# A change to a kernel

A Trainium2 kernel in raw Bass. Each change is traced through the code before it is run; then its result is given, and at the end why.

## The inputs

From the reference program:

~~~python
D_MODEL = 1024
BATCH = 1
SEQ = 256
DEPTH = 2
DEC_BATCH = 8
DEC_SEQ = 4
PAST_LEN = 1024
PAGE_SIZE = 128
N_MIXERS = 2
N_RET_LAYERS = (DEPTH + 1) // 2
N_MOBA_LAYERS = DEPTH // 2
RET_HEADS = 4
RET_DK = 256
RET_DV = 512
RET_CHUNK = 128
RET_QK = RET_HEADS * RET_DK
RET_V = RET_HEADS * RET_DV
MOBA_HEADS = 8
MOBA_DH = 128
MOBA_W = MOBA_HEADS * MOBA_DH
MOBA_BLOCK = 256
MOBA_TOPK = 3
MOBA_QBLK = 16
EPS = 1e-6
NEG = -1e30
kernel_name = "retnet_moba_hybrid_step"
_drawn_inputs = setup_inputs
def setup_inputs(seed: int = 0) -> dict:
    key = jax.random.key(seed)
    ks = jax.random.split(key, 20)
    n_pages = PAST_LEN // PAGE_SIZE
    used = DEC_BATCH * n_pages
    n_pool = used + max(1, used // 4)
    f32 = jnp.float32
    D = D_MODEL
    nrm = lambda k, shape, s: jax.random.normal(k, shape, f32) * s
    page_table = jax.random.permutation(ks[0], n_pool)[:used].reshape(DEC_BATCH, n_pages).astype(jnp.int32)
    return {
        "x_prompt": nrm(ks[1], (BATCH, SEQ, D), 1.0),
        "x_sample": nrm(ks[2], (DEC_BATCH, DEC_SEQ, D), 1.0),
        "c_prompt": nrm(ks[3], (BATCH, D), 1.0),
        "c_sample": nrm(ks[4], (DEC_BATCH, D), 1.0),
        "state_ret": nrm(ks[5], (N_RET_LAYERS, DEC_BATCH, RET_HEADS, RET_DK, RET_DV), 0.1),
        "cache_k": nrm(ks[6], (N_MOBA_LAYERS, n_pool, PAGE_SIZE, MOBA_HEADS, MOBA_DH), 1.0),
        "cache_v": nrm(ks[7], (N_MOBA_LAYERS, n_pool, PAGE_SIZE, MOBA_HEADS, MOBA_DH), 1.0),
        "page_table": page_table,
        "norm_g": 1.0 + nrm(ks[8], (DEPTH, D), 0.02),
        "w_ada": nrm(ks[9], (DEPTH, D, 3 * D), 0.5 * D ** -0.5),
        "b_ada": nrm(ks[10], (DEPTH, 3 * D), 0.02),
        "w_ret_in": nrm(ks[11], (N_RET_LAYERS, D, 2 * RET_QK + 2 * RET_V), D ** -0.5),
        "ret_gn_g": 1.0 + nrm(ks[12], (N_RET_LAYERS, RET_HEADS, RET_DV), 0.02),
        "w_ret_out": nrm(ks[13], (N_RET_LAYERS, RET_V, D), RET_V ** -0.5),
        "w_moba_in": nrm(ks[14], (N_MOBA_LAYERS, D, 4 * MOBA_W), D ** -0.5),
        "moba_q_g": 1.0 + nrm(ks[15], (N_MOBA_LAYERS, MOBA_DH), 0.02),
        "moba_k_g": 1.0 + nrm(ks[16], (N_MOBA_LAYERS, MOBA_DH), 0.02),
        "w_moba_out": nrm(ks[17], (N_MOBA_LAYERS, MOBA_W, D), MOBA_W ** -0.5),
    }
def setup_inputs(seed=0):
    import zlib
    import numpy as np
    out = dict(_drawn_inputs(seed))
    spreads = {}
    factors = {}
    for name, (base, spread) in spreads.items():
        noise = np.random.default_rng([zlib.crc32(name.encode()), seed]).standard_normal(out[name].shape)
        drawn = base * np.exp(spread * noise) if base else spread * noise
        out[name] = __import__('jax').numpy.asarray(drawn.astype(out[name].dtype))
    for name, factor in factors.items():
        out[name] = (out[name] * factor).astype(out[name].dtype)
    return out
~~~

## The kernel

This version passes the check below. Parts that the changes do not touch are left out, as marked.

~~~python
from contextlib import ExitStack
import numpy as np
import concourse.bass as bass
from concourse import mybir
F32 = mybir.dt.float32
F32R = mybir.dt.float32r
I32 = mybir.dt.int32
ALU = mybir.AluOpType
ACT = mybir.ActivationFunctionType
AX_X = mybir.AxisListType.X
P = 128
D = 1024
KT = D // P
CH = 512
NP = 256
NS = 8
TS = 4
ROWS = NP + NS * TS
RH, DK, DV = 4, 256, 512
MH, DH = 8, 128
PAGES = 8
PAST = PAGES * P
EPS = 1e-6
NEG = -1e30
# ... lines 25 to 33 stand in the diff
        out[name] = (at, n)
        at += n
# ... lines 36 to 80 left out
SPLIT = [("ret", h, b) for h in range(RH) for b in range(3)] + [("moba", c, 0) for c in range(6)]
LOW_BY = {u: "vector" if u[0] == "ret" and u[2] else "gpsimd" for u in SPLIT}
LOW_LAG = 2
def stream_units():
    units = [("ada", 0, c) for c in ADA_FIRST]
    for h in range(RH):
# ... lines 87 to 96 stand in the diff
        if s == NS - 1:
            units.append(("mout", 0, 0))
        units += [("v", s, 0), ("v", s, 1)]
        if s == G_AFTER:
            units.append(("moba", 7, 0))
    units.append(("mout", 1, 0))
    return units
def bank_plan():
    plan, count, turn = {}, [0] * 8, {"pair": 0, "misc": 0}
    def use(label, bank):
        plan[label] = (bank, count[bank])
        count[bank] += 1
# ... lines 109 to 116 left out
    def project(tag):
        use(("part",) + tag, 4)
        pair(("row",) + tag + (0,), ("row",) + tag + (1,))
        use(("row",) + tag + (2,), 5)
    def ada(layer, chunks):
        for c in chunks:
            use(("part", "ada", layer, c), 4)
            pair(("mod", layer, c, 0), ("mod", layer, c, 1))
# ... lines 125 to 132 left out
    def new(h, s):
        misc(("new", h, s, 0))
        misc(("new", h, s, 1))
    for h in range(RH):
# ... lines 137 to 148 left out
        for layer, c in ADA_AT.get(h, ()):
            ada(layer, (c,))
# ... lines 151 to 153 left out
        use(("part", "o", h), 4)
        pair(("row", "o", h, 0), ("row", "o", h, 1))
# ... lines 156 to 173 stand in the diff
            misc(("pT", which, n, 0))
            misc(("pT", which, n, 1))
    for c in range(6):
        use(("part", "moba", c), 4)
        pair(("row", "moba", c, 0), ("row", "moba", c, 1))
        if c >= 4:
            turn_rows(c - 4)
        use(("row", "moba", c, 2), 5)
# ... lines 182 to 199 stand in the diff
            prompt_values(s + 1)
        if s:
            use(("pY", s - 1), 3)
        if s == NS - 1:
            use(("pY", s), 3)
            pair(("row", "mout", 0, 0), ("row", "mout", 0, 1))
# ... lines 206 to 212 stand in the diff
    use(("OT", NS - 1), 5)
    for c in range(2):
        use(("part", "mout", c), 4)
        use(("row", "mout", c, 2), 5)
    return plan
def build(nc, t):
    units = stream_units()
# ... lines 220 to 227 left out
    with ExitStack() as ctx:
        def sem(name):
            return ctx.enter_context(nc.semaphore(name))
# ... lines 231 to 234 left out
        consts = sb("consts", [P, cwidth])
        X = sb("x_rows", [P, 3, D])
        mod_at = -(-nc.sbuf_base // 32) * 32
        mod = sb("modulation", [P, 3, 2, D])
        hT_at = -(-nc.sbuf_base // 32) * 32
        hT = sb("h_turned", [P, KT, ROWS])
# ... lines 241 to 243 left out
        part = sb("partial", [P, CH])
# ... lines 245 to 271 left out
        L0, _ = place(spec0)
# ... lines 273 to 275 left out
        h_high = rounded("h_high", (KT, ROWS), hT_at)
# ... lines 277 to 279 left out
        h_low = [rounded("h_low_0", (KT, NP), mod_at + 4 * 4 * D),
                 rounded("h_low_1", (KT, NP), in_arena(spec1, "G") + 4 * D)]
        L1, end1 = place(spec1)
        h_rows = arena[:, 0:3 * D].rearrange("p (a b) -> p a b", a=3)
# ... lines 284 to 290 left out
        py = [L1["py"], norm_b[:, 512:768].rearrange("p (a b) -> p a b", a=2)]
# ... lines 292 to 296 left out
        bank = [ctx.enter_context(nc.psum_tensor(f"bank{b}", [P, CH], F32)) for b in range(8)]
# ... lines 298 to 301 left out
        ident = const("ident")
        SUMSQ, ROOT, RSTD, MEANVAR, SD, RSD = 0, 3, 6, 10, 16, 19
        MS, MSD, RMS4, BN = 24, 28, 32, 36
        PNEG, PSUM, PRS = 42, 44, 46
        DEN, RDEN, PICK, LOW, TOPT, TIE, PEN, BMAX, MAXB, BIAS, SUMS, DENS = 48, 49, 50, 52, 53, 54, 58, 62, 66, 68, 74, 80
        def st(at, n=1):
            return stat[:, at:at + n]
        landed = [sem(f"landed{i}") for i in range(RING)]
        full = [sem(f"bank_full{b}") for b in range(8)]
        free = [sem(f"bank_read{b}") for b in range(8)]
# ... lines 312 to 318 stand in the diff
        sumsq, root, dve_step, h_ready = sem("sumsq"), sem("root"), sem("dve_step"), sem("h_ready")
        kM_ready, silu_ready, gate_ready, sT_ready = (
            sem(n) for n in ("kM_ready", "silu_ready", "gate_ready", "sT_ready"))
        state_new = sem("state_new")
        state_out = [sem(f"state_out{i}") for i in range(2 * RH)]
        var_ready, sd_ready, y_ready, x_done = (sem(n) for n in ("var_ready", "sd_ready", "y_ready", "x_done"))
        sq_ready, ms_ready, msd_ready, qk_rows = (sem(n) for n in ("sq_ready", "ms_ready", "msd_ready", "qk_rows"))
        yTs_ready = sem("yTs_ready")
        h_high_ready, high_ready, high_used = sem("h_high_ready"), sem("high_ready"), sem("high_used")
        low_ready = {e: sem("low_ready_" + e) for e in ("vector", "gpsimd")}
        h_joined = sem("h_joined")
        v_half_used = sem("v_half_used")
        qb_ready, qd_ready, kt_ready, new_k_ready = (
            sem(n) for n in ("qb_ready", "qd_ready", "kt_ready", "new_k_ready"))
        bias_ready, P_ready, px_ready, pP_ready, pr_ready, py_ready = (
            sem(n) for n in ("bias_ready", "P_ready", "px_ready", "pP_ready", "pr_ready", "py_ready"))
        prompt_state_out, k_out, rows_out = sem("prompt_state_out"), sem("k_out"), sem("rows_out")
        def wait_full(eng, label):
            b, n = plan[label]
            eng.wait_ge(full[b], n + 1)
            return bank[b]
        def wait_read(eng, label):
            b, n = plan[label]
            eng.wait_ge(free[b], n + 1)
# ... lines 343 to 368 left out
        def _(sp):
            def released(n):
# ... lines 371 to 373 left out
                elif kind == "ret":
                    wait_full(sp, ("row", "ret", a, b, 1))
                elif kind == "rout" and b == 0:
                    sp.wait_ge(half_used, a + 1)
                elif kind in ("rout", "moba"):
                    wait_full(sp, ("row", kind, a, 1))
                elif kind == "state":
                    for s in range(4 * b, 4 * b + 4):
                        sp.wait_ge(state_new, NS * a + s + 1)
                        sp.dma_start(t["state_sample"][0, s, a].rearrange("(k p) v -> p k v", p=P),
                                     state_slot(a, s)).then_inc(state_out[2 * a + b], 16)
                    sp.wait_ge(state_out[2 * a + b], 64)
                elif kind == "k":
                    sp.wait_ge(kt_ready, 8 * a + 4 * b + 4)
                elif kind == "v" and b == 0:
                    sp.wait_ge(v_half_used, a + 1)
                elif kind == "v":
                    wait_full(sp, ("PV", a))
            xs = t["x_sample"].rearrange("b s d -> (b s) d")
# ... lines 393 to 403 stand in the diff
                    sp.dma_start(norm_b[:, :], t["norm_g"][0:1, :].partition_broadcast(P)).then_inc(norm_in[0], 16)
# ... lines 405 to 407 left out
                w = slot.rearrange("p (k n) -> p k n", k=KT)
                if kind == "ada":
                    src = t["w_ada"][a].rearrange("(k p) n -> p k n", p=P)
                    sp.dma_start(w, src[:, :, b * CH:(b + 1) * CH]).then_inc(got, 16)
                elif kind == "ret":
                    src = t["w_ret_in"][0].rearrange("(k p) n -> p k n", p=P)
                    if b == 0:
                        sp.dma_start(w[:, :, 0:DK], src[:, :, a * DK:(a + 1) * DK]).then_inc(got, 16)
                        at = RH * DK + a * DK
                        sp.dma_start(w[:, :, DK:2 * DK], src[:, :, at:at + DK]).then_inc(got, 16)
                    else:
                        at = 2 * RH * DK + (b - 1) * RH * DV + a * DV
                        sp.dma_start(w, src[:, :, at:at + DV]).then_inc(got, 16)
# ... lines 421 to 448 left out
        def _(pe):
# ... lines 450 to 457 left out
            def add_groups(tag):
                label = ("row",) + tag + (2,)
# ... lines 460 to 469 stand in the diff
                        label = ("part",) + tag if n == 2 else ("row",) + tag + (n,)
                        if half == 0:
                            outs[n] = open_bank(label)
                        o = outs[n]
                        for k in range(KT):
                            kk = half * KT + k
                            if n == 2:
                                g = 32 * (k % 4)
# ... lines 478 to 487 stand in the diff
                            last.then_inc(half_used, 1)
                add_groups(tag)
            def project_parts(tag, unit, extra=()):
                n, m = split_at(unit)
                layer = int(unit[0] == "moba")
                xs = [[part_[:, :, i * P:(i + 1) * P] for i in range(2)] for part_ in (h_high, h_low[layer])]
                high, low = w_high[layer], w_low[:, unit_at[unit] % RING]
                w = wait_unit(pe, unit).rearrange("p (k n) -> p k n", k=KT)
                o = open_bank(("part",) + tag)
                for k in range(KT):
                    g = 32 * (k % 4)
                    last = pe.matmul(o[g:g + 32, :], hT[:, k, NP:ROWS], w[:, k, :], start=k < 4, stop=k >= 4)
                sealed(last, ("part",) + tag)
                o = [open_bank(("row",) + tag + (i,)) for i in range(2)]
                extra = list(extra)
                for k in range(KT + LOW_LAG):
# ... lines 504 to 513 left out
                    extra = extra[2:]
                    if k >= LOW_LAG:
                        kk = k - LOW_LAG
                        pe.wait_ge(low_ready[LOW_BY[unit]], KT * m + kk + 1)
                        for i in range(2):
                            last = pe.matmul(o[i][:, :], xs[0][i][:, kk, :], low[:, kk, :], start=False,
# ... lines 520 to 525 left out
            def ada(layer, chunks):
                for c in chunks:
                    label = ("part", "ada", layer, c)
                    w = wait_unit(pe, ("ada", layer, c)).rearrange("p (k n) -> p k n", k=KT)
                    o = open_bank(label)
                    one = 6 * layer + c
                    pe.matmul(o[0:32, :], ident[:, one:one + 1].broadcast_to([P, 32]), bias_ada[:, :],
                              start=True, stop=False)
                    for k in range(KT):
                        g = 32 * (k % 4)
                        last = pe.matmul(o[g:g + 32, :], cT[:, k, :], w[:, k, :], start=0 < k < 4, stop=k >= 4)
                    sealed(last, label)
                    for n, pick in ((0, "pick_prompt"), (1, "pick_seq")):
                        o = open_bank(("mod", layer, c, n))
                        wait_read(pe, label)
                        sealed(pe.matmul(o[:, :], const(pick), part[:, :], start=True, stop=True),
                               ("mod", layer, c, n))
            def turn(label, srcs):
                o = open_bank(label)
                for i, src in enumerate(srcs):
                    last = pe.transpose(o[:, i * P:(i + 1) * P], src, ident)
# ... lines 547 to 556 left out
            def turn_y(h):
                for n in range(3):
                    pe.wait_ge(y_ready, 3 * h + n + 1)
                    turn(("yT", h, n), [L0["y"][:, n, k * P:(k + 1) * P] for k in range(4)])
# ... lines 561 to 571 left out
            def new(h, s, j):
                def product():
                    if s == 0 and j == 0:
                        pe.wait_ge(kM_ready, h + 1)
                        pe.wait_ge(v_parts, 2 * h + 2)
                    o = open_bank(("new", h, s, j))
                    sealed(pe.matmul(o[:, :], kM[:, s, j * P:(j + 1) * P], vmix[:, :], start=True, stop=True),
                           ("new", h, s, j))
                return product
            for h in range(RH):
# ... lines 582 to 593 left out
                for n in range(3):
                    wait_read(pe, ("qkT", h, n))
                    m = P if n < 2 else 32
                    for j in range(2):
                        last = pe.matmul(o[:, n * P:n * P + m], qkT[:, n, 2 + j, :], qkT[:, n, j, 0:m],
# ... lines 599 to 609 left out
                for s in range(NS):
                    wait_unit(pe, ("state", h, s // 4))
                    old = state_slot(h, s)
                    for j in range(2):
                        n = 2 * s + j
                        g = 32 * (n % 4)
                        last = pe.matmul(o[g:g + 32, :], L0["qpad"][:, j, 32 * s:32 * s + 32], old[:, j, :],
# ... lines 617 to 622 left out
                for j in range(2):
                    wait_read(pe, ("S1", h, j))
                    last = pe.matmul(o[:, :], qkT[:, 1, j, :], L0["S1"][:, j, :], start=False, stop=j == 1)
                sealed(last, ("row", "o", h, 1))
                add_groups(("o", h))
                for j in range(2):
# ... lines 629 to 647 stand in the diff
                    pe.wait_ge(qk_rows, 6 * (which + 1))
                    turn(("pT", which, n, half), [row_qk[:, which, n, (4 * half + j) * P:(4 * half + j + 1) * P]
                                                  for j in range(4)])
                return turns
            for c in range(6):
                project_parts(("moba", c), ("moba", c, 0), [None] * (7 if c == 4 else 11) + [
# ... lines 654 to 659 left out
            for c in (4, 5):
                for n in range(3):
                    wait_read(pe, ("row", "moba", c, n))
            kt = L1["kt"].rearrange("p (h j) n -> p h j n", h=MH)
            pts = L1["PTs"].rearrange("p w (g i m) -> p w g i m", g=4, i=4)
            def sample_scores(s):
# ... lines 666 to 670 left out
                for e in range(2):
                    for j in range(4):
                        for g in range(4):
                            last = pe.matmul(o[32 * g:32 * g + 32, 0:288], qs[:, g, j, e, :], kt[:, 2 * g + e, j, :],
                                             start=e == 0 and j == 0, stop=e == 1 and j == 3)
                sealed(last, ("QK", s))
            def sample_values(s):
# ... lines 678 to 686 left out
                for half in range(2):
                    vv = wait_unit(pe, ("v", s, half)).rearrange("p (i n) -> p i n", i=4)
                    for i in range(4):
                        for g in range(4):
                            last = pe.matmul(o[32 * g:32 * g + 8, 0:2 * DH], pts[:, half, g, i, :],
# ... lines 692 to 695 left out
                for g in range(4):
                    last = pe.matmul(o[32 * g:32 * g + 8, 0:2 * DH], pts[:, 2, g, 0, :],
# ... lines 698 to 714 left out
            def prompt_tile(tag, xT, n):
                w = wait_unit(pe, tag + (0,)).rearrange("p (k n) -> p k n", k=KT)
                o = open_bank(("row",) + tag + (n,))
                for k in range(KT):
                    last = pe.matmul(o[:, :], xT[:, k, n * P:(n + 1) * P], w[:, k, :], start=k == 0, stop=k == KT - 1)
                sealed(last, ("row",) + tag + (n,))
            def sample_tile(tag):
                w = wait_unit(pe, tag + (0,)).rearrange("p (k n) -> p k n", k=KT)
                o = open_bank(("part",) + tag)
                for k in range(KT):
                    g = 32 * (k % 4)
                    last = pe.matmul(o[g:g + 32, :], hT[:, k, NP:ROWS], w[:, k, :], start=k < 4, stop=k >= 4)
                sealed(last, ("part",) + tag)
            def head_turned(h):
                pe.wait_ge(py_ready, 2 * h + 2)
                turn(("pY", h), [py[h % 2][:, n, :] for n in range(2)])
# ... lines 731 to 749 stand in the diff
                    prompt_values(s + 1)
                if s:
                    head_turned(s - 1)
                if s == NS - 1:
                    head_turned(s)
                    for h in (s - 1, s):
                        wait_read(pe, ("pY", h))
                    for n in range(2):
# ... lines 758 to 764 stand in the diff
                                            for j in range(4)])
            prompt_tile(("mout", 1), pyT, 0)
# ... lines 767 to 773 left out
        def _(act):
            readers = []
            def copy_part(tag):
                o = wait_full(act, ("part",) + tag)
                if readers:
                    wait_full(act, readers[-1])
                read_out(nc.scalar.activation(part[:, :], o[:, :], ACT.Copy), ("part",) + tag)
                readers.append(("mod", tag[1], tag[2], 1) if tag[0] == "ada" else ("row",) + tag + (2,))
# ... lines 782 to 797 left out
            def high_weights(u, pairs):
                n, _ = split_at(u)
# ... lines 800 to 809 left out
            def turn_h(layer):
                for n in range(3):
                    for half in range(2):
# ... lines 813 to 815 left out
                        o = wait_full(act, ("hT", layer, n, half))
# ... lines 817 to 819 left out
            act.wait_ge(consts_in, 16)
# ... lines 821 to 823 left out
            for c in ADA_FIRST:
                copy_part(("ada", 0, c))
# ... lines 826 to 831 stand in the diff
                copy_part(("ret", h, 0))
                high_weights(("ret", h, 1), range(2, 4))
# ... lines 834 to 868 left out
                copy_part(("o", h))
                for n in range(3):
                    act.wait_ge(var_ready, 3 * h + n + 1)
                    nc.scalar.activation(st(SD + n), st(MEANVAR + 2 * n + 1), ACT.Sqrt,
# ... lines 873 to 887 stand in the diff
            copy_part(("ada", 1, ADA_GATE[1]))
            turn_h(1)
            high_weights(("moba", 0, 0), range(2, 4))
# ... lines 891 to 925 left out
            def prompt_exps(h):
                act.wait_ge(px_ready, h + 1)
                nc.scalar.activation(px[:, 0:P], px[:, 0:P], ACT.Exp, bias=st(PNEG), accum_out=st(PSUM))
                nc.scalar.activation(px[:, P:3 * P], px[:, P:3 * P], ACT.Exp, bias=st(PNEG + 1),
                                     accum_out=st(PSUM + 1)).then_inc(pP_ready, 1)
# ... lines 931 to 936 left out
            def prompt_rows(h):
# ... lines 938 to 940 left out
                    wait_full(act, ("pY", h - 2))
# ... lines 942 to 951 stand in the diff
            def head_turned(h):
                o = wait_full(act, ("pY", h))
                read_out(nc.scalar.activation(pyT[:, h, :], o[:, 0:NP], ACT.Copy), ("pY", h))
            def sequence_turned(s):
                o = wait_full(act, ("OT", s))
                read_out(nc.scalar.activation(
                    oT[:, :, TS * s:TS * s + TS].rearrange("p (g e) q -> p g e q", g=4),
                    o[:, 0:P].rearrange("p (g m) -> p g m", g=4)[:, :, 0:8].rearrange("p g (e q) -> p g e q", e=2),
# ... lines 960 to 971 stand in the diff
                    prompt_turned(s + 1)
# ... lines 973 to 977 left out
                for b in range(5):
                    m = slice(64 * b, min(64 * b + 64, 288))
                    last = nc.scalar.activation(x[:, m], x[:, m], ACT.Exp, bias=st(BIAS + b),
                                                accum_out=st(SUMS + b))
                last.then_inc(P_ready, 1)
# ... lines 983 to 985 left out
                nc.scalar.activation(L1["PTs"][:, 0:2, :].rearrange("p a b -> p (a b)"), o[:, 0:2 * P], ACT.Copy)
                nc.scalar.activation(st(DENS, 5), o[:, 3 * P:3 * P + 5], ACT.Copy, accum_out=st(DEN))
                read_out(nc.scalar.activation(L1["PTs"][0:32, 2, :], o[0:32, 2 * P:3 * P], ACT.Copy), ("PT", s))
# ... lines 989 to 995 stand in the diff
                        read_out(nc.scalar.activation(GT[:, 4 * half:4 * half + 4, :],
# ... lines 997 to 999 left out
            copy_part(("mout", 0))
            copy_part(("mout", 1))
        @block.gpsimd
        def _(pool):
            nc.gpsimd.memset(c_rows, 0.0).then_inc(pool_zeroed, 1)
            nc.gpsimd.memset(bias_ada[:, :], 0.0).then_inc(pool_zeroed, 1)
            wait_full(pool, ("mod", 0, ADA_FIRST[-1], 0))
            pool.dma_start(L0["gn"], t["ret_gn_g"].rearrange("o h v -> o (h v)").partition_broadcast(P)
                           ).then_inc(gn_in, 16)
            wait_read(pool, ("mod", 0, 3, 0))
            wait_read(pool, ("mod", 0, 3, 1))
            pool.dma_start(norm_b[:, :], t["norm_g"][1:2, :].partition_broadcast(P)).then_inc(norm_in[1], 16)
# ... lines 1012 to 1017 stand in the diff
                    wait_full(pool, ("new", h - 1, NS - 1, 1))
# ... lines 1019 to 1021 left out
                nc.gpsimd.tensor_tensor(
                    kM[:, :, :], kmix[:, :].bitcast(F32).unsqueeze(1).broadcast_to([P, NS, DK]),
                    const("kmask_s").unsqueeze(2).broadcast_to([P, NS, DK]), ALU.mult).then_inc(kM_ready, 1)
                for n in range(3):
                    wait_read(pool, ("row", "ret", h, 2, n))
                    nc.gpsimd.tensor_tensor(G[:, n, :], G[:, n, :], L0["gn"][:, h * DV:(h + 1) * DV],
                                            ALU.mult).then_inc(gate_ready, 1)
                def gate_rows(n):
                    wait_read(pool, ("row", "o", h, n))
                    pool.wait_ge(gate_ready, 3 * h + n + 1)
                    nc.gpsimd.tensor_tensor(y[:, n, :], y[:, n, :], G[:, n, :], ALU.mult).then_inc(y_ready, 1)
# ... lines 1033 to 1048 left out
            low_weights(pool, nc.gpsimd.tensor_tensor, ("moba", 0, 0))
            for c in range(5):
                low_weights(pool, nc.gpsimd.tensor_tensor, ("moba", c + 1, 0))
# ... lines 1052 to 1054 left out
                for n in range(3):
                    wait_read(pool, ("row", "moba", c, n))
                    r = row_qk[:, which, n, (c % 2) * CH:(c % 2 + 1) * CH].rearrange("p (h d) -> p h d", h=4)
                    nc.gpsimd.tensor_tensor(r, r, gains[:, which, :].unsqueeze(1).broadcast_to([P, 4, DH]),
                                            ALU.mult).then_inc(qk_rows, 1)
# ... lines 1060 to 1062 left out
            def pad_queries(s):
# ... lines 1064 to 1067 left out
                for i in range(4):
                    for e in range(2):
                        dst = L1["qd"][32 * i:32 * i + 32, s % 2, :].rearrange("p (g j e m) -> p g j e m", g=4, j=4, e=2)
                        at = 8 * i + TS * e
                        last = nc.gpsimd.tensor_copy(dst[:, :, :, e, at:at + TS],
                                                     qb[32 * i:32 * i + 32, :, e, :, TS * s:TS * s + TS])
# ... lines 1074 to 1095 stand in the diff
                    wait_read(pool, ("row", "moba", 6 + h // 4, n))
                    nc.gpsimd.tensor_tensor(py[h % 2][:, n, :], py[h % 2][:, n, :],
                                            L1["G"][:, n, h * DH:(h + 1) * DH], ALU.mult).then_inc(py_ready, 1)
            yp = t["y_prompt"][0].rearrange("(n p) d -> n p d", p=P)
            ys = t["y_sample"].rearrange("b s d -> (b s) d")
            for n in range(3):
                pool.wait_ge(x_done, 3 + n + 1)
                pool.dma_start(yp[n] if n < 2 else ys, X[:, n, :] if n < 2 else X[0:32, 2, :]).then_inc(rows_out, 16)
            pool.wait_ge(rows_out, 96)
            pool.wait_ge(k_out, 48)
            pool.wait_ge(prompt_state_out, 16 * RH)
# ... lines 1107 to 1109 left out
        def _(dve):
            steps = [0]
            def link(ins):
                steps[0] += 1
                ins.then_inc(dve_step, 1)
                dve.wait_ge(dve_step, steps[0])
# ... lines 1116 to 1127 stand in the diff
                for c in chunks:
                    at = (c % 2) * CH
                    for n in range(2):
                        label = ("mod", layer, c, n)
                        o = wait_full(dve, label)
                        if c // 2 == 1:
                            dve.wait_ge(norm_in[layer], 16)
                            ins = nc.vector.scalar_tensor_tensor(mod[:, 0, n, at:at + CH], o[:, :], 1.0,
                                                                 norm_b[:, at:at + CH], ALU.add, ALU.mult)
                        else:
                            ins = nc.vector.tensor_copy(mod[:, 1 + c // 4, n, at:at + CH], o[:, :])
                        read_out(ins, label)
                        wait_read(dve, label)
# ... lines 1141 to 1151 left out
            def add_to_x(tag, c, tiles=range(3)):
                cs = slice(c * CH, (c + 1) * CH)
                for n in tiles:
# ... lines 1155 to 1159 left out
                    ins = nc.vector.tensor_tensor(X[:, n, cs], X[:, n, cs], tmp, ALU.add)
                    if c == 1:
                        ins.then_inc(x_done, 1)
            for half in range(2):
                label = ("cT", half)
                o = wait_full(dve, label)
# ... lines 1166 to 1175 stand in the diff
                    for j in range(2):
                        label = ("new", h, s, j)
                        o = wait_full(dve, label)
                        sv = state_slot(h, s)[:, j, :]
                        read_out(nc.vector.scalar_tensor_tensor(sv, sv, (1.0 - 2.0 ** (-5.0 - h)) ** TS, o[:, :],
                                                                ALU.mult, ALU.add), label)
                    wait_read(dve, ("new", h, s, 1))
                    dve.sem_inc(state_new, 1)
            for h in range(RH):
# ... lines 1185 to 1221 left out
                def layer_norm(n):
# ... lines 1223 to 1225 left out
                    nc.vector.bn_aggr(st(MEANVAR + 2 * n, 2), st(BN, 6)).then_inc(var_ready, 1)
                    dve.wait_ge(sd_ready, 3 * h + n + 1)
                    link(nc.vector.reciprocal(st(RSD + n), st(SD + n)))
                    if h:
                        wait_full(dve, ("yT", h - 1, n))
                    read_out(nc.vector.tensor_scalar(L0["y"][:, n, :], o[:, :], st(MEANVAR + 2 * n), st(RSD + n),
                                                     ALU.subtract, ALU.mult), label)
                for n in range(3):
                    layer_norm(n)
                for j in range(2):
                    label = ("S2", h, j)
# ... lines 1237 to 1250 stand in the diff
            for c in range(6):
                for n in range(3):
                    label = ("row", "moba", c, n)
                    done = 3 * c + n
                    o = wait_full(dve, label)
                    if c < 4:
                        dve.wait_ge(sq_ready, done + 1)
                        nc.vector.tensor_reduce(st(MS, 4), squares.rearrange("p (h d) -> p h d", h=4), AX_X,
                                                ALU.add).then_inc(ms_ready, 1)
# ... lines 1260 to 1262 left out
                        ins = nc.vector.scalar_tensor_tensor(dst, o[:, :].rearrange("p (h d) -> p h d", h=4),
# ... lines 1264 to 1278 left out
                read_out(nc.vector.scalar_tensor_tensor(px, const("dist_p"), -(2.0 ** (-8.0 * (h + 1) / MH)),
                                                        o[:, 0:3 * P], ALU.mult, ALU.add), ("pS", h))
# ... lines 1281 to 1299 left out
                link(nc.vector.tensor_scalar(st(PICK, 2), const("hmask"), st(RDEN), None, ALU.mult))
# ... lines 1301 to 1324 left out
                nc.vector.tensor_tensor(x[:, 0:2 * P], o[:, 0:2 * P], const("alibi"), ALU.add)
# ... lines 1326 to 1342 left out
                link(nc.vector.scalar_tensor_tensor(st(TIE, 4), bsum, st(LOW), const("tie"), ALU.is_equal, ALU.mult))
# ... lines 1344 to 1380 left out
~~~

## The check

Each version is built for the chip and then run in the instruction-level simulator with its race detector on. The run must end, and the outputs must be finite and agree with the reference within bounds. A version can fail by a data race, a semaphore race, a deadlock, NaN or inf, wrong values, a read of memory that it has not written, or a refusal by the build. The simulator fills memory that was never written with NaN and refuses most reads of bytes that still belong to an earlier tile.

## Change 1, to the kernel above

~~~diff
--- before.py
+++ after.py
@@ -25,9 +25,11 @@
 RING = 4
 ADA_FIRST, ADA_GATE = (2, 3, 0, 1), (4, 5)
 RET_VT = RH * DV // P
-CONSTS = [("ident", P), ("rep", P), ("pick_prompt", P), ("pick_seq", P), ("pick_den", P), ("dec_p", RH * P), ("dec_s", RH * 32), ("qdec_p", RH), ("kdec_p", RH), ("qdec_s", RH),
-          ("kdec_s", RH), ("kmask_s", NS), ("tie", 4), ("hmask", 2), ("eps", 1), ("dist_p", 3 * P), ("alibi", 2 * P),
-          ("alibi_new", NS * 32)]
+CONSTS_FIRST = [("ident", P), ("rep", P), ("pick_prompt", P), ("pick_seq", P), ("eps", 1)]
+CONSTS = CONSTS_FIRST + [
+    ("pick_den", P), ("dec_p", RH * P), ("dec_s", RH * 32), ("qdec_p", RH), ("kdec_p", RH), ("qdec_s", RH),
+    ("kdec_s", RH), ("kmask_s", NS), ("tie", 4), ("hmask", 2), ("dist_p", 3 * P), ("alibi", 2 * P),
+    ("alibi_new", NS * 32)]
 def const_columns():
     at, out = 0, {}
     for name, n in CONSTS:
@@ -87,10 +89,9 @@
         units += [("ret", h, 0), ("ret", h, 1), ("ret", h, 2)]
         units += [("ada",) + x for x in ADA_AT.get(h, ())]
         units += [("state", h, 0), ("state", h, 1)]
-    units += [("ada", 1, c) for c in ADA_FIRST[:2]]
-    units += [("rout", 0, 0), ("rout", 0, 1)] + [("ada", 1, c) for c in ADA_FIRST[2:]]
+    units += [("rout", 0, 0), ("rout", 0, 1)] + [("ada", 1, c) for c in ADA_FIRST[:3]]
     units += [("rout", 1, 0), ("rout", 1, 1)]
-    units += [("ada", 1, c) for c in ADA_GATE]
+    units += [("ada", 1, c) for c in ADA_FIRST[3:] + ADA_GATE]
     units += [("moba", c, 0) for c in range(7)]
     for s in range(NS):
         units += [("k", s, 0), ("k", s, 1)]
@@ -156,18 +157,14 @@
         use(("row", "o", h, 2), 5)
         misc(("S2", h, 0))
         misc(("S2", h, 1))
-    for i in range(2):
-        ada(1, (ADA_FIRST[i],))
-        new(RH - 1, 2 * i)
-        new(RH - 1, 2 * i + 1)
+    for s in range(NS):
+        new(RH - 1, s)
     for n in range(3):
         misc(("yT", RH - 1, n))
-    for s in range(NS // 2, NS):
-        new(RH - 1, s)
     project(("rout", 0))
-    ada(1, ADA_FIRST[2:])
+    ada(1, ADA_FIRST[:3])
     project(("rout", 1))
-    ada(1, ADA_GATE)
+    ada(1, ADA_FIRST[3:] + ADA_GATE)
     turn_h(1)
     def turn_rows(which):
         for n in range(2):
@@ -182,18 +179,22 @@
     def prompt_values(h):
         use(("pP", h), 1)
         use(("pO", h), 2)
-    def g_chunk(c):
-        use(("part", "moba", c), 4)
-        use(("row", "moba", c, 0), 0)
-        use(("row", "moba", c, 1), 3)
-        use(("row", "moba", c, 2), 5)
+    def g_chunk(c, tiles):
+        for n in tiles:
+            if n == 0:
+                use(("part", "moba", c), 4)
+            use(("row", "moba", c, n), 3 * n)
+            if n == 1:
+                use(("row", "moba", c, 2), 5)
     use(("pS", 0), 0)
-    g_chunk(6)
+    g_chunk(6, (0,))
     prompt_values(0)
     for s in range(NS):
         if s + 1 < MH:
             use(("pS", s + 1), 0)
         use(("QK", s), 6)
+        if s == 0:
+            g_chunk(6, (1,))
         if s:
             use(("OT", s - 1), 5)
         if s + 1 < MH:
@@ -206,7 +207,7 @@
         use(("PT", s), 4)
         use(("PV", s), 7)
         if s == G_AFTER:
-            g_chunk(7)
+            g_chunk(7, range(2))
             use(("GT", 0), 4)
             use(("GT", 1), 5)
     pair(("row", "mout", 1, 0), ("row", "mout", 1, 1))
@@ -312,7 +313,7 @@
         half_used = sem("half_used")
         consts_in, x_in, c_in, gn_in, gains_in, pages_in = (
             sem(n) for n in ("consts_in", "x_in", "c_in", "gn_in", "gains_in", "pages_in"))
-        bias_in = sem("bias_in")
+        bias_in, tables_in = sem("bias_in"), sem("tables_in")
         norm_in = [sem(f"norm_in{i}") for i in range(2)]
         k_parts, v_parts = sem("k_parts"), sem("v_parts")
         psum_zeroed, pool_zeroed, c_silu = sem("psum_zeroed"), sem("pool_zeroed"), sem("c_silu")
@@ -393,11 +394,14 @@
             sp.wait_ge(pool_zeroed, 2)
             sp.dma_start(c_rows[0:1, :], t["c_prompt"]).then_inc(c_in, 16)
             sp.dma_start(c_rows[1:1 + NS, :], t["c_sample"]).then_inc(c_in, 16)
-            sp.dma_start(consts[:, :], t["consts"]).then_inc(consts_in, 16)
+            first = sum(n for _, n in CONSTS_FIRST)
+            sp.dma_start(consts[:, 0:first], t["consts"][:, 0:first]).then_inc(consts_in, 16)
             sp.dma_start(bias_ada[0:12, :], t["b_ada"].rearrange("l (c n) -> (l c) n", c=6)).then_inc(bias_in, 16)
             page = None
             for n, (kind, a, b) in enumerate(units):
-                if n == 1:
+                if n == len(ADA_FIRST):
+                    sp.dma_start(consts[:, first:], t["consts"][:, first:]).then_inc(tables_in, 16)
+                if n == 3:
                     sp.dma_start(X[:, 0:2, :], t["x_prompt"][0].rearrange("(n p) d -> p n d", p=P)).then_inc(x_in, 16)
                     for i in range(4):
                         sp.dma_start(X[32 * i:32 * i + 32, 2, :], xs).then_inc(x_in, 16)
@@ -460,10 +464,12 @@
                 o = open_bank(label)
                 wait_read(pe, ("part",) + tag)
                 sealed(pe.matmul(o[:, :], const("rep"), part[:, :], start=True, stop=True), label)
-            def project(tag, xT, tiles, extra=()):
+            def project(tag, xT, tiles, extra=(), between=None):
                 extra = list(extra)
                 outs, halves = {}, len(tiles)
                 for half in range(halves):
+                    if half and between:
+                        between()
                     w = wait_unit(pe, tiles[half]).rearrange("p (k n) -> p k n", k=KT)
                     ends = half == halves - 1
                     for n in (2, 0, 1):
@@ -478,10 +484,10 @@
                                 last = pe.matmul(o[g:g + 32, :], xT[:, kk, NP:ROWS], w[:, k, :],
                                                  start=kk < 4, stop=ends and k >= 4)
                             else:
+                                if extra:
+                                    extra.pop(0)()
                                 last = pe.matmul(o[:, :], xT[:, kk, n * P:(n + 1) * P], w[:, k, :],
                                                  start=kk == 0, stop=ends and k == KT - 1)
-                                if extra and k < KT - 1:
-                                    extra.pop(0)()
                         if ends:
                             sealed(last, label)
                         elif n == 1:
@@ -629,19 +635,16 @@
                     o = open_bank(("S2", h, j))
                     sealed(pe.matmul(o[:, :], kd[:, 1, j * P:(j + 1) * P], v[:, 1, :], start=True, stop=True),
                            ("S2", h, j))
-            for i in range(2):
-                ada(1, (ADA_FIRST[i],))
-                for s in (2 * i, 2 * i + 1):
-                    for j in range(2):
-                        new(RH - 1, s, j)()
-            turn_y(RH - 1)
-            for n in range(3):
-                wait_read(pe, ("yT", RH - 1, n))
+            def last_head_turned():
+                turn_y(RH - 1)
+                for n in range(3):
+                    wait_read(pe, ("yT", RH - 1, n))
+            assert (RH - 1) * DV >= D
             project(("rout", 0), L0["yT"], [("rout", 0, 0), ("rout", 0, 1)],
-                    [new(RH - 1, s, j) for s in range(NS // 2, NS) for j in range(2)])
-            ada(1, ADA_FIRST[2:])
+                    [new(RH - 1, s, j) for s in range(NS) for j in range(2)], last_head_turned)
+            ada(1, ADA_FIRST[:3])
             project(("rout", 1), L0["yT"], [("rout", 1, 0), ("rout", 1, 1)])
-            ada(1, ADA_GATE)
+            ada(1, ADA_FIRST[3:] + ADA_GATE)
             turn_h(1)
             def turn_rows(which, n, half):
                 def turns():
@@ -731,19 +734,23 @@
             def sequence_turned(s):
                 wait_read(pe, ("PV", s))
                 turn(("OT", s), [L1["oc"]])
-            def g_chunk(c):
-                sample_tile(("moba", c))
-                pe.wait_ge(h_joined, 1)
-                for n in range(2):
+            def g_chunk(c, tiles):
+                for n in tiles:
+                    if n == 0:
+                        sample_tile(("moba", c))
+                    pe.wait_ge(h_joined, n + 1)
                     prompt_tile(("moba", c), hT, n)
-                add_groups(("moba", c))
+                    if n == 1:
+                        add_groups(("moba", c))
             prompt_scores(0)
-            g_chunk(6)
+            g_chunk(6, (0,))
             prompt_values(0)
             for s in range(NS):
                 if s + 1 < MH:
                     prompt_scores(s + 1)
                 sample_scores(s)
+                if s == 0:
+                    g_chunk(6, (1,))
                 if s:
                     sequence_turned(s - 1)
                 if s + 1 < MH:
@@ -758,7 +765,7 @@
                         prompt_tile(("mout", 0), pyT, n)
                 sample_values(s)
                 if s == G_AFTER:
-                    g_chunk(7)
+                    g_chunk(7, range(2))
                     for half in range(2):
                         wait_read(pe, ("row", "moba", 6 + half, 2))
                         turn(("GT", half), [L1["G"][:, 2, (4 * half + j) * P:(4 * half + j + 1) * P]
@@ -826,6 +833,7 @@
             turn_h(0)
             act.wait_ge(h_ready, 3)
             high_weights(("ret", 0, 0), range(4))
+            act.wait_ge(tables_in, 16)
             q, k, kd = L0["q"], L0["k"], L0["kd"]
             for h in range(RH):
                 high_weights(("ret", h, 1), range(2))
@@ -873,15 +881,14 @@
                                          bias=const("eps")).then_inc(sd_ready, 1)
                     if h + 1 < RH:
                         high_weights(("ret", h + 1, 0), (n,) if n < 2 else (2, 3))
-            for c in ADA_FIRST[:2]:
-                copy_part(("ada", 1, c))
             for n in range(3):
                 turned(L0["yT"][:, 4 * RH - 4:4 * RH, :], ("yT", RH - 1, n), n)
             copy_part(("rout", 0))
-            for c in ADA_FIRST[2:]:
+            for c in ADA_FIRST[:3]:
                 copy_part(("ada", 1, c))
             copy_part(("rout", 1))
             norm_rows(1)
+            copy_part(("ada", 1, ADA_FIRST[3]))
             copy_part(("ada", 1, ADA_GATE[0]))
             act.wait_ge(prompt_state_out, 16 * RH)
             high_weights(("moba", 0, 0), range(2))
@@ -942,10 +949,11 @@
                 nc.scalar.activation(py[h % 2][:, 0, :], o[:, 0:DH], ACT.Copy, scale=st(PRS))
                 read_out(nc.scalar.activation(py[h % 2][:, 1, :], o[:, DH:2 * DH], ACT.Copy, scale=st(PRS + 1)),
                          ("pO", h))
-            def gate_values(c):
-                copy_part(("moba", c))
-                act.wait_ge(h_joined, 1)
-                for n in range(3):
+            def gate_values(c, tiles):
+                act.wait_ge(h_joined, 2)
+                for n in tiles:
+                    if n == 0:
+                        copy_part(("moba", c))
                     label = ("row", "moba", c, n)
                     o = wait_full(act, label)
                     read_out(nc.scalar.activation(L1["G"][:, n, (c - 6) * CH:(c - 5) * CH], o[:, :], ACT.Silu), label)
@@ -960,12 +968,14 @@
                     ACT.Copy), ("OT", s))
             act.wait_ge(new_k_ready, 1)
             prompt_exps(0)
-            gate_values(6)
+            gate_values(6, (0,))
             prompt_turned(0)
             prompt_rows(0)
             for s in range(NS):
                 if s + 1 < MH:
                     prompt_exps(s + 1)
+                if s == 0:
+                    gate_values(6, (1, 2))
                 if s:
                     sequence_turned(s - 1)
                 if s + 1 < MH:
@@ -989,7 +999,7 @@
                 if s + 1 < MH:
                     prompt_rows(s + 1)
                 if s == G_AFTER:
-                    gate_values(7)
+                    gate_values(7, range(3))
                     for half in range(2):
                         label = ("GT", half)
                         o = wait_full(act, label)
@@ -1012,6 +1022,7 @@
             pool.wait_ge(gn_in, 16)
             pool.wait_ge(consts_in, 16)
             y, G = L0["y"], L0["G"]
+            pool.wait_ge(tables_in, 16)
             low_weights(pool, nc.gpsimd.tensor_tensor, ("ret", 0, 0))
             for h in range(RH):
                 if h:
@@ -1074,22 +1085,25 @@
                 last.then_inc(qd_ready, 1)
             pool.wait_ge(low_ready["gpsimd"], KT * sum(e == "gpsimd" for e in LOW_BY.values()))
             pad_queries(0)
-            vp = t["v_prompt"][0, 0].rearrange("(n p) h d -> n p (h d)", p=P)
-            for c in (4, 5):
-                for n in range(3):
-                    wait_read(pool, ("row", "moba", c, n))
+            pool.wait_ge(qd_ready, 1)
             for n in range(2):
-                pool.dma_start(vp[n], L1["v"][:, n, :]).then_inc(rows_out, 16)
-            pool.dma_start(t["v_sample"][0].rearrange("b s h d -> (b s) (h d)"), L1["v"][0:32, 2, :]
-                           ).then_inc(rows_out, 16)
-            pool.wait_ge(qd_ready, 1)
-            nc.gpsimd.tensor_tensor(hT[:, :, 0:NP], h_high[:, :, 0:NP].bitcast(F32), h_low[1][:, :, :].bitcast(F32),
-                                    ALU.add).then_inc(h_joined, 1)
-            pool.wait_ge(h_joined, 1)
+                ms = slice(n * P, (n + 1) * P)
+                nc.gpsimd.tensor_tensor(hT[:, :, ms], h_high[:, :, ms].bitcast(F32), h_low[1][:, :, ms].bitcast(F32),
+                                        ALU.add).then_inc(h_joined, 1)
+            pool.wait_ge(h_joined, 2)
             for s in range(NS):
                 if s + 1 < NS:
                     pad_queries(s + 1)
                     pool.wait_ge(qd_ready, s + 2)
+                if s == 0:
+                    vp = t["v_prompt"][0, 0].rearrange("(n p) h d -> n p (h d)", p=P)
+                    for c in (4, 5):
+                        for n in range(3):
+                            wait_read(pool, ("row", "moba", c, n))
+                    for n in range(2):
+                        pool.dma_start(vp[n], L1["v"][:, n, :]).then_inc(rows_out, 16)
+                    pool.dma_start(t["v_sample"][0].rearrange("b s h d -> (b s) (h d)"), L1["v"][0:32, 2, :]
+                                   ).then_inc(rows_out, 16)
                 h = s
                 wait_read(pool, ("pO", h))
                 for n in range(2):
@@ -1116,12 +1130,15 @@
             for b in range(8):
                 last = nc.vector.memset(bank[b][:, :], 0.0)
             last.then_inc(psum_zeroed, 1)
-            def h_of(layer):
+            def h_scaled(layer):
                 dve.wait_ge(root, layer + 1)
                 link(nc.vector.reciprocal(st(RSTD, 3), st(ROOT, 3)))
                 for n in range(3):
-                    link(nc.vector.scalar_tensor_tensor(h_rows[:, n, :], X[:, n, :], st(RSTD + n),
-                                                        mod[:, 0, n // 2, :], ALU.mult, ALU.mult))
+                    last = nc.vector.scalar_tensor_tensor(h_rows[:, n, :], X[:, n, :], st(RSTD + n),
+                                                          mod[:, 0, n // 2, :], ALU.mult, ALU.mult)
+                link(last)
+            def h_shifted(layer):
+                for n in range(3):
                     nc.vector.tensor_tensor(h_rows[:, n, :], h_rows[:, n, :], mod[:, 1, n // 2, :],
                                             ALU.add).then_inc(h_ready, 1)
             def modulation(layer, chunks):
@@ -1166,10 +1183,13 @@
                 read_out(nc.vector.tensor_copy(cT[:, 4 * half:4 * half + 4, :],
                                                o[:, :].rearrange("p (k m) -> p k m", k=4)[:, :, 0:32]), label)
             dve.wait_ge(consts_in, 16)
-            modulation(0, ADA_FIRST)
-            h_of(0)
+            modulation(0, ADA_FIRST[:2])
+            h_scaled(0)
+            modulation(0, ADA_FIRST[2:])
+            h_shifted(0)
             turn_h(0)
             nc.vector.memset(L0["qpad"], 0.0)
+            dve.wait_ge(tables_in, 16)
             v, qkT = L0["v"], L0["qkT"]
             def states(h, sequences):
                 for s in sequences:
@@ -1237,14 +1257,13 @@
                     o = wait_full(dve, label)
                     S = L0["S1"][:, j, :]
                     read_out(nc.vector.scalar_tensor_tensor(S, S, gamma ** P, o[:, :], ALU.mult, ALU.add), label)
-            for i in range(2):
-                modulation(1, (ADA_FIRST[i],))
-                states(RH - 1, (2 * i, 2 * i + 1))
-            states(RH - 1, range(NS // 2, NS))
+            states(RH - 1, range(NS))
             add_to_x(("rout", 0), 0)
-            modulation(1, ADA_FIRST[2:])
+            modulation(1, ADA_FIRST[:3])
             add_to_x(("rout", 1), 1)
-            h_of(1)
+            h_scaled(1)
+            modulation(1, ADA_FIRST[3:])
+            h_shifted(1)
             turn_h(1)
             modulation(1, ADA_GATE)
             dve.wait_ge(prompt_state_out, 16 * RH)
~~~

### Trace

1. Hunks, in order.
 - `CONSTS` is reordered; `CONSTS_FIRST` comes first with 4*128+1 = 513 columns.
 - `stream_units` reorders ada layer 1 around rout.
 - `bank_plan` puts all `new(3, s)` before `yT`, moves the ada chunks, and splits `g_chunk` by tile (banks 4, 0, 3, 5).
 - Semaphore `tables_in` is added. SP splits the `consts` load and moves the X load to n == 3.
 - PE `project` gains `between` and pops extras before each matmul. The tail of head 3 and `g_chunk` change.
 - ACT, Pool and DVE wait on `tables_in`. ACT changes its copy order and `gate_values`.
 - Pool splits the join into `hT` in two and moves the v stores.
 - DVE splits `h_of` into `h_scaled` and `h_shifted`.

2. Constants. The ranges `0:first` and `first:` are disjoint, each with its own semaphore raised once by 16. Ident, rep, both picks and eps are in the first. Pool waits `tables_in` before `kmask_s`, DVE before its head loop, ACT before its head loop. PE has no such wait, yet `pick_den` is a table. PE meets it, if at all, only in the second layer, after waiting on results that ACT, DVE and Pool produced behind their own table waits. Is the load blocked? It is issued at n == 4, above `released`; with RING = 4 the first four units have no earlier occupant. X at n == 3 is likewise reachable. No cycle.

3. Unit order against PE. SP gives rout(0,0), rout(0,1), ada 2,3,0, rout(1,0), rout(1,1), ada 1,4,5. PE gives project 0, `ADA_FIRST[:3]` = 2,3,0, project 1, then `(1,)+(4,5)`. Equal. Ring: if rout(0,0) is unit r, the states are r-2 and r-1. rout(0,1) reuses r-3, not a state. Ada chunk 2 (r+2) waits for state(3,0), so for `state_new`, whose products are issued in rout 0's first half. That half needs only unit r, so it proceeds.

4. Extras. `new` for 8 sequences times 2 gives 16 products. In half 0, n = 2 pops none; n = 0 pops 8 and n = 1 pops 8. All 16 go out before `between()` turns yT. The plan has 16 misc uses and then three yT; counts and order agree. The products use misc banks, while the open rout groups are in bank 4 and a pair; a `start` there does not clear the rout bits.

5. Does half 0 read yT too early? It reads kk 0..7, heads 0 and 1. The wait on head 3's yT now comes in `between`. PE has already passed `add_groups(("o", 3))`, which waits the part read by ACT `copy_part(("o", 3))`. The Trainium skill says ScalarE's queue is strict FIFO, and the copies of heads 0 and 1 belong to earlier trips; the exact lines are left out. Half 1 reads 8..15, after all three yT(3, n) waits. ACT writes tiles 12..15, which half 0 does not touch.

6. ACT and DVE around rout. ACT: yT, part rout 0, ada 2,3,0, part rout 1, `norm_rows(1)`, ada 1, ada 4. DVE: states, add 0, modulation 2,3,0, add 1, `h_scaled`, modulation 1, `h_shifted`. `norm_rows(1)` needs `x_done` from add 1, which needs rows from PE after the part rout 1 copy. That copy is before the norm. `h_scaled` waits root 2, which precedes ACT's ada 1 copy. PE can wait for that copy without holding back either one. No cycle.

7. `h_scaled(0)` runs with only chunks 2 and 3. These give c//2 == 1, so `mod[:, 0]`, both halves: what it reads. Chunks 0 and 1 write `mod[:, 1]`, read in `h_shifted`. For layer 1 chunk 0 is earlier and chunk 1 sits between. The modulation ends in `wait_read(dve, label)`. The first two scales are no longer linked, but VectorE is FIFO and `link(last)` waits for the last, so the first two outputs are not read behind an unfinished write.

8. Does the earlier write of `h_rows` hit a live buffer? PE still reads `cT` and `bias_ada` for ada 0 and 1. Both serve layer 1 as well, after the old `h_of(0)` had written the same arena bytes, so they cannot lie under `h_rows`. `c_rows` was consumed before `cT`. In layer 1 the last add implies rout 1's yT reads are finished.

9. G chunk 6. PE: pS0, tile 0, values 0, pS1, QK0, tile 1 and groups. Banks: 0; 4 and 0; 1 and 2; 0; 6; 3 and 5. The plan matches. ACT: exps 0, part and row 0, turned 0, rows 0, exps 1, rows 1 and 2. pS1 needs bank 0 read, done in `gate_values(6, (0,))`. Row 2 needs the part read, done at n == 0. `k(1,0)` reuses moba 6's slot and waits `("row", "moba", 6, 1)`, so the weights survive until tile 1. Chunk 7 with `range(2)` keeps part, 0, 3, 5.

10. `h_low_1` starts 4*D bytes into G and covers G tiles 1 and 2. ACT waits `h_joined` 2 before any G write, so both join reads are over. PE tile 0 waits 1 and tile 1 waits 2; the half being written then is columns 128..255, disjoint from tile 0's. Samples at NP:ROWS are untouched. The in-place join uses equal addresses.

11. Does the join overwrite `h_high` while PE streams moba 5? The waits for the rows of chunks 4 and 5 used to precede the join; now they are inside s == 0, after it. What remains includes the Pool's own `low_ready`, which does not show PE consumption, and `pad_queries(0)`, which must wait for `qb`. Queries are copied in 32-partition blocks from `qb`, and no PSUM label for sample queries shows in the plan, which points to DVE as producer. If DVE builds `qb` after its `for c in range(6)` loop, it has passed `wait_full` of rows (5, 0) and (5, 1), and these imply PE finished with `h_high` and `h_low[1]`. If it does so inside the loop at c = 4, there is a race. Those lines (1264-1278, 1064-1067) are left out, so this stays open.

12. v stores: the waits for rows 4 and 5 still precede them; three plus three stores give 96 on `rows_out`. Pool's G products wait rows (6, n) for n = 0, 1, which PE reaches without `py_ready` 2; `head_turned(0)` comes at s = 1. No cycle.

13. Weighing: every printed order closes. The riskiest access is the Pool's write of `hT` over `h_high`, no longer guarded by the row waits; its likely closure is DVE's row waits before `qb_ready`. The forecast is a pass, with a data race there as the main alternative.

Verdict before the run: it passes the check (chance of passing: 68 in 100).

### Result

The version failed with a data race.

~~~text
RaceCondition: Single-core race (core 0)
WRITE(h_turned) without proper synchronization with prior op READ(h_high_52) which is PE instruction #1580, but this WRITE is only synchronized with PE instructions through #1567.
Prior Instruction I-3496 :  PE Matmult wait:S[low_ready_gpsimd]>=73 out=[dt.float32@bank2_set:[[512, 128], [1, 512]]] in=[dt.float32r@weights_low_53_set+4096:[[16384, 128], [1, 512]], dt.float32r@h_high_52_set:[[2304, 128], [1, 128]]] start_tensor_calc=False stop_tensor_calc=False tile_size=(128, 128) tile_position=(0, 0) 
Current Instruction I-5661 :  PL TensorTensor wait:S[qd_ready]>=1 out=[dt.float32@h_turned_set:[[2304, 128], [288, 8], [1, 128]]] in=[dt.float32@h_high_52_set:[[2304, 128], [288, 8], [1, 128]], dt.float32@h_low_1_57_set:[[2048, 128], [256, 8], [1, 128]]] op=AluOpType.add  update:S[h_joined]++1
~~~

## Trying a fix

Step 11 named this race: I-5661 is the join behind `qd_ready` 1, ordered only through PE #1567; Matmult #1580, waiting for 73 = 8*9+1, is unit `("moba", 5, 0)` reading `h_high`. The waits for rows 4 and 5 must precede both join halves; the stores may stay after.

~~~diff
--- before.py
+++ after.py
@@ -1086,4 +1086,7 @@
             pool.wait_ge(low_ready["gpsimd"], KT * sum(e == "gpsimd" for e in LOW_BY.values()))
             pad_queries(0)
+            for c in (4, 5):
+                for n in range(3):
+                    wait_read(pool, ("row", "moba", c, n))
             pool.wait_ge(qd_ready, 1)
             for n in range(2):
@@ -1098,7 +1101,4 @@
                 if s == 0:
                     vp = t["v_prompt"][0, 0].rearrange("(n p) h d -> n p (h d)", p=P)
-                    for c in (4, 5):
-                        for n in range(3):
-                            wait_read(pool, ("row", "moba", c, n))
                     for n in range(2):
                         pool.dma_start(vp[n], L1["v"][:, n, :]).then_inc(rows_out, 16)
~~~

A bank's read follows its sealed product, so the waits for rows (5, 0) and (5, 1) put every `h_high` and `h_low[1]` read of chunk 5 before the join. The passing kernel made the same waits before its join, so no new cycle is expected, and the stores still follow them. No count or space changes. The remaining risk is a second fault in a later reordered part, such as the split of chunk 6, which the race hid. Chance of passing: 88 in 100.

The patched version passed the check.

The run confirms that the waits for the rows, put back ahead of the join, close the race, and that the split join and the later stores can stay; the patched version was not run on a chip. It cures the fault with more order than needed: the join touches only columns `0:NP`, yet waits for DVE's reads and for tile 2. The try's "must" is too strict: of the six waits, those for rows (5, 0) and (5, 1) cover the reads, since PE finishes its products in order. That m = 9 is unit `("moba", 5, 0)` rests on the left-out `split_at`, and that each of the two rows is sealed after its last product rests on the left-out lines 520 to 525.

## Why change 1 failed

A write over aliased bytes has to be ordered after the last read of them; the checker states this in its message, and the Trainium skill's architecture page calls unsynchronised access by independent engines a real hazard. `wait_read` for rows 4 and 5 protected the join before the change. On a chip PE could take joined values for rounded ones while `h_low` is added as well; the size of the error was not measured.

The trace in hindsight. Step 11 found the exact place and listed two remaining waits, then supposed a closure: "If DVE builds `qb` after its `for c in range(6)` loop". Step 13 turned that supposition into "its likely closure" and a pass.

The printed code gave no support for it. `project_parts(("moba", c), ...)` is one loop over c, and the Pool's in-place product on `row_qk[:, which, n, (c % 2) * CH:...]`, two chunks to each `which`, points to chunks 0 and 1 for the queries. The plan turns the two prompt tiles of `which` = 0 already at `c - 4` = 0, inside chunk 4. Those turns do not place `qb`, whose lines are left out, but sample queries come from the same chunks 0 and 1, so their data need nothing from chunk 5, whereas the moved waits named chunk 5 directly. The `low_ready` count, `KT` times ten Pool units, shows that the Pool made the weights, not that PE has consumed those of chunk 5.

Step 11's other half is right: a race if `qb` does not wait for chunk 5. Step 10 tested the join only against later readers of `hT` and later writes of `G`, not the earlier reader of `h_high`.

Step 9 names the wrong unit. After moba 6 come k(0,0), k(0,1), v(0,0) and v(0,1), so with `RING = 4` it is v(0,1) that reuses moba 6's slot, and k(1,0) reuses that of k(0,0). The wait on `("row", "moba", 6, 1)` then stands before the load of v(0,1), which PE needs only in `sample_values(0)`, after tile 1, so the step's conclusion holds.

To carry over. When a block of waits moves past a write, list every earlier access to the same bytes that those waits covered, under any name, and look for a remaining wait, direct or through a chain, that follows each of them. A semaphore raised by the producer of the operands does not by itself show that they were consumed.
